# A change to a kernel

A Trainium2 kernel in raw Bass. Each change is traced through the code before it is run; then its result is given, and at the end why.

## The inputs

From the reference program:

~~~python
D_MODEL = 1024
BATCH = 1
SEQ = 4096
DEPTH = 1
D_MIX = D_MODEL
POOL_WIDTH = D_MIX // 2
RWKV_WIDTH = D_MIX - POOL_WIDTH
POOL_WINDOWS = (2, 4, 8, 16)
POOL_GROUPS = len(POOL_WINDOWS)
POOL_GROUP_DIM = POOL_WIDTH // POOL_GROUPS
RWKV_HEAD_DIM = 64
RWKV_HEADS = RWKV_WIDTH // RWKV_HEAD_DIM
DECAY_LORA = 64
ICLR_LORA = 64
GN_EPS = 64e-5
NORM_EPS = 1e-6
OFF_POOL_V = 0
OFF_POOL_G = OFF_POOL_V + POOL_WIDTH
OFF_R = OFF_POOL_G + POOL_WIDTH
OFF_K = OFF_R + RWKV_WIDTH
OFF_V = OFF_K + RWKV_WIDTH
OFF_WD = OFF_V + RWKV_WIDTH
OFF_AD = OFF_WD + DECAY_LORA
OFF_RG = OFF_AD + ICLR_LORA
D_IN_PROJ = OFF_RG + RWKV_WIDTH
SHIFT_COLS = OFF_RG - OFF_R
kernel_name = "hymba_pool_rwkv7_hybrid"
_drawn_inputs = setup_inputs
def setup_inputs(seed: int = 0) -> dict:
    key = jax.random.key(seed)
    ks = jax.random.split(key, 24)
    f = jnp.float32
    L = DEPTH
    nrm = lambda k, shp, sc: jax.random.normal(k, shp, f) * sc
    return {
        "x": jax.random.normal(ks[0], (BATCH, SEQ, D_MODEL), f),
        "c": jax.random.normal(ks[1], (BATCH, D_MODEL), f),
        "w_ada": nrm(ks[2], (L, D_MODEL, 3 * D_MODEL), D_MODEL ** -0.5),
        "b_ada": nrm(ks[3], (L, 3 * D_MODEL), 0.01),
        "norm_gain": 1.0 + nrm(ks[4], (L, D_MODEL), 0.05),
        "w_in": nrm(ks[5], (L, D_MODEL, D_IN_PROJ), D_MODEL ** -0.5),
        "pool_w": nrm(ks[6], (L, POOL_GROUPS, POOL_GROUP_DIM, POOL_GROUP_DIM), POOL_GROUP_DIM ** -0.5),
        "pool_scale": 1.0 + nrm(ks[7], (L, POOL_WIDTH), 0.1),
        "mu": jax.random.uniform(ks[8], (L, SHIFT_COLS), f),
        "w0": jax.random.uniform(ks[9], (L, RWKV_WIDTH), f, minval=-6.0, maxval=1.0),
        "w_lora_up": nrm(ks[10], (L, DECAY_LORA, RWKV_WIDTH), 0.1 * DECAY_LORA ** -0.5),
        "a0": nrm(ks[11], (L, RWKV_WIDTH), 0.1),
        "a_lora_up": nrm(ks[12], (L, ICLR_LORA, RWKV_WIDTH), 0.1 * ICLR_LORA ** -0.5),
        "k_k": 0.85 + nrm(ks[13], (L, RWKV_WIDTH), 0.05),
        "k_a": 1.0 + nrm(ks[14], (L, RWKV_WIDTH), 0.05),
        "r_k": nrm(ks[15], (L, RWKV_HEADS, RWKV_HEAD_DIM), 0.1),
        "lnx_w": 1.0 + nrm(ks[16], (L, RWKV_WIDTH), 0.05),
        "lnx_b": nrm(ks[17], (L, RWKV_WIDTH), 0.01),
        "w_out": nrm(ks[18], (L, D_MIX, D_MODEL), D_MIX ** -0.5),
        "final_gain": 1.0 + nrm(ks[19], (D_MODEL,), 0.05),
    }
def setup_inputs(seed=0):
    import zlib
    import numpy as np
    out = dict(_drawn_inputs(seed))
    spreads = {}
    factors = {'b_ada': 4.5, 'w_lora_up': 8.0, 'a0': 3.273, 'lnx_w': 3.616, 'lnx_b': 27.007}
    for name, (base, spread) in spreads.items():
        noise = np.random.default_rng([zlib.crc32(name.encode()), seed]).standard_normal(out[name].shape)
        drawn = base * np.exp(spread * noise) if base else spread * noise
        out[name] = __import__('jax').numpy.asarray(drawn.astype(out[name].dtype))
    for name, factor in factors.items():
        out[name] = (out[name] * factor).astype(out[name].dtype)
    return out
~~~

## The kernel

This version passes the check below. Parts that the changes do not touch are left out, as marked.

~~~python
from contextlib import ExitStack
import math
import concourse.bass as bass
from concourse import mybir
F32 = mybir.dt.float32
BF16 = mybir.dt.bfloat16
ALU = mybir.AluOpType
ACT = mybir.ActivationFunctionType
AX = mybir.AxisListType
P = 128
D = 1024
KT = D // P
SEQ = 4096
POOLW = 512
PT = POOLW // P
# ... lines 16 to 27 left out
J1 = T1 // P
TH = T1 // 2
KH = KT // 2
# ... lines 31 to 45 left out
for _n, _k in (("b_ada", 24), ("norm_gain", 8), ("mu", 13), ("pool_scale", 4), ("w0", 4), ("a0", 4),
               ("k_k", 4), ("k_a", 4), ("r_k", 4), ("lnx_w", 4), ("lnx_b", 4), ("c", 8)):
    ROWS[_n] = (sum(k for _, k in ROWS.values()), _k)
NROWS = sum(k for _, k in ROWS.values())
class Signal:
    def __init__(self, sem, per, start=0):
        self.sem, self.per, self.start = sem, per, start
# ... lines 53 to 57 left out
    def block(self, n):
        self.n, self.count = n, {}
# ... lines 60 to 65 left out
    def wait(self, signal, k, back=0):
        self.eng.wait_ge(signal.sem, signal.at(self.n, k - back * signal.per))
# ... lines 68 to 76 left out
def let_through(eng, gate):
    eng.sem_inc(gate, 1)
# ... lines 79 to 86 left out
def build(nc, A, out):
    h1 = nc.dram_tensor("h1_dram", (SEQ, D), F32, kind="Internal").ap()
    xt = nc.dram_tensor("xt_dram", (N2, P, KT, T2), F32, kind="Internal").ap()
    ctx = ExitStack()
    with ctx:
        def sb(name, shape, dt=F32, stack=ctx):
            return stack.enter_context(nc.sbuf_tensor(name, shape, dt))
        def sem(name, stack=ctx):
            return stack.enter_context(nc.semaphore(name))
        banks = [ctx.enter_context(nc.psum_tensor(f"banks{b}", [P, n, 512], F32)) for b, n in ((0, 2), (2, 2), (4, 1), (5, 2), (7, 1))]
        bank = [t[:, i] for t, n in zip(banks, (2, 2, 1, 2, 1)) for i in range(n)]
        step_banks = [banks[1], banks[3]]
        wts = sb("wts", [P, KT * R_COLS])
# ... lines 100 to 115 left out
        vec = sb("vec", [P, NROWS])
        mod = sb("mod", [P, 16])
        gsc = sb("gsc", [P, KT])
        sc = rows[:, 96:96 + 3 * KT].rearrange("p (a k) -> p a k", a=3)
        omu = sb("omu", [P, MIX])
        negv = sb("negv", [P, 2, NP])
        oka = sb("oka", [P, NP])
        eps = sb("eps", [P, 3])
        def v(name, t=0, n=1):
            return vec[:, ROWS[name][0] + t:ROWS[name][0] + t + n]
        junk = sb("junk", [P, D], BF16)
        W2 = ((0, 4, 0), (4, 4, 4096), (8, 4, 8192), (13, 4, 12288), (12, 1, 16384))
        def w2_group(t):
            t0, n, at = next(g for g in W2 if g[0] <= t < g[0] + g[1])
            return wts[:, at:at + KT * n * P].rearrange("p (k c) -> p k c", k=KT), t - t0
        def w2_tile(k, t):
            group, q = w2_group(t)
            return group[:, k, q * P:(q + 1) * P]
        w2_in = [sem(f"w2_in{t0}") for t0, _, _ in W2]
        small_in = sem("small_in")
        sp_gate = sem("sp_gate")
        pe_gate = sem("pe_gate")
        w_in_v = A["w_in"][0].rearrange("(k p) n -> p k n", p=P)
        w_out_v = A["w_out"][0].rearrange("(k p) n -> p k n", p=P)
        mm_ps1, sum_ready1, diff_ready1, h_ready1, yc_ready1 = (Signal(sem(n), k) for n, k in (
            ("mm_ps", 7 * PT), ("combined", 7 * PT), ("diff_ready", PT), ("h_ready", 2 * J1), ("yc_ready", 2)))
        xT_stored = sem("xT_stored")
        h_stored = sem("h_stored")
        def first_pass():
            st = ctx
            tiles = ExitStack()
            rows_in, wo1_in = sem("rows_in", st), sem("wo1_in", st)
            raw_u_in = [sem(f"raw_u_in{k}", st) for k in range(0, KT, 2)]
            raw_g_in, poolw_in = sem("raw_g_in", st), sem("poolw_in", st)
            fold_t_ps, fold_t_ok = sem("fold_t_ps", st), sem("fold_t_ok", st)
            fold_ps, fold_ok = sem("fold_ps", st), sem("fold_ok", st)
            a22_ok, wsum_ok = sem("a22_ok", st), sem("wsum_ok", st)
            ada_in = [sem(f"ada_in{k}", st) for k in range(6)]
            ada_gate_in = [sem(f"ada_gate_in{k}", st) for k in range(3)]
            ada_used, gate_used = sem("ada_used", st), sem("gate_used", st)
            consts, vec_ps, vec_ok = sem("consts", st), sem("vec_ps", st), sem("vec_ok", st)
            sc_exp, sc_ok, gsc_ok, wo1_ok = sem("sc_exp", st), sem("sc_ok", st), sem("gsc_ok", st), sem("wo1_ok", st)
            consts2, gate_ps, mod_ps = sem("consts2", st), sem("gate_ps", st), sem("mod_ps", st)
            mod_ok, dve_link, pool_link = sem("mod_ok", st), sem("dve_link", st), sem("pool_link", st)
            ada = A["w_ada"][0].rearrange("(k p) n -> p k n", p=P)
            flat_in = {"r_k": A["r_k"][0].rearrange("h d -> (h d)"), "c": A["c"][0]}
            x_in = wo2
            part = [fgain[:, i * TH:(i + 1) * TH] for i in range(3)]
            inv_cnt = rows[:, 0:PT * 16].rearrange("p (g t) -> p g t", g=PT)
            stat = rows[:, PT * 16:PT * 16 + 3 * J1].rearrange("p (a j) -> p a j", a=3)
            xT = sb("xT", [P, KT, T1], stack=tiles)
            ts = sb("ts", [P, 4, KH, TH], stack=tiles)
            u = sb("u", [P, PT, HALO + T1], stack=tiles)
            win = sb("win", [P, 3, HALO + T1], stack=tiles)
            gc = sb("gc", [P, PT, T1], stack=tiles)
            gate = sb("gate", [P, PT, T1], stack=tiles)
            yc = sb("yc", [P, PT, T1], stack=tiles)
            wo1 = sb("wo1", [P, PT, D], stack=tiles)
            xr = sb("xr", [P, J1, D], stack=tiles)
            tiles.close()
            w1 = wts[:, 0:7 * PT * KH * P].rearrange("p (g q k c) -> p g q k c", g=PT, q=7, k=KH)
            A11, A12, A22, S1, S2, S3, S4 = range(7)
            x_loaded = sem("x_loaded", st)
            xr_loaded = sem("xr_loaded", st)
            cnt_ready = sem("cnt_ready", st)
            norm_own = Signal(sem("norm_own", st), 2 * J1 + 1)
            xn_ready = Signal(sem("xn_ready", st), 1)
            xT_ps = Signal(sem("xT_ps", st), KT)
            xT_ready = Signal(sem("xT_ready", st), KT)
            t_ready = Signal(sem("t_ready", st), 4)
            p1_ready = Signal(sem("p1_ready", st), PT)
            mm_ps, sum_ready, diff_ready, h_ready, yc_ready = mm_ps1, sum_ready1, diff_ready1, h_ready1, yc_ready1
            halo_ready = Signal(sem("halo_ready", st), 1)
            gx_ready = Signal(sem("gx_ready", st), PT)
            gclamp_ready = Signal(sem("gclamp1_ready", st), PT)
            gln_own = Signal(sem("gln1_own", st), PT)
            gsig_ready = Signal(sem("gsig1_ready", st), PT)
            gate_ready = Signal(sem("gate_ready", st), PT)
            win_own = Signal(sem("win_own", st), 6)
            win_ready = Signal(sem("win_ready", st), PT)
            diff_first = Signal(sem("diff_first", st), 2 * PT)
            out_ps = Signal(sem("out_ps", st), 2 * J1)
            x_v = A["x"][0].rearrange("(n j p) d -> n p j d", p=P, j=J1)
            x_t = A["x"][0].rearrange("(m p) d -> m p d", p=P)
            h1_t = h1.rearrange("(m p) d -> m p d", p=P)
            def pick(*views):
                return [v.rearrange("p a b -> p (a b)") for v in views]
            ada_stage = pick(xT[:, 0:4, :], xT[:, 4:8, :], ts[:, 0:2].rearrange("p a k t -> p (a k) t"),
                             ts[:, 2:4].rearrange("p a k t -> p (a k) t"), gc[:, :, :], gate[:, :, :])
            ada_sum, gate_sum = yc[:, :, :].rearrange("p a b -> p (a b)"), xr[:, 0, :]
            gate_stage = [wts[:, 7 * PT * KH * P + i * D:7 * PT * KH * P + (i + 1) * D] for i in range(3)]
            raw_u = wo1[:, :, :].rearrange("p g (h c) -> p (g h) c", h=2)
            raw_g = xr[:, :, :].rearrange("p j (h c) -> p (j h) c", h=2)
            setup = u[:, :, :].rearrange("p g t -> p (g t)")
            poolw = setup[:, 0:PT * P].rearrange("p (g o) -> p g o", g=PT)
            fold_t = [setup[:, (j + 1) * 512:(j + 2) * 512] for j in range(2)]
            BANK_T, BANK_OUT = (0, 1, 2, 3), (7, 6)
            BANK_FIRST = (0, 1, 3, 4, 6, 7, 2, 1)
            FIRST_AT = (1, 3, 4, 5, 2, 6, 7)
            U2, V2, U3, C22, C11, C21, C12 = range(1, 8)
            def product_ps(g, i):
                return bank[i][:, 0:TH]
            def sync(sp, first_loads):
                def load_x(n):
                    let_through(sp, sp_gate)
                    sp.dma_start(x_in[:, :, :], rows_of(x_v, n)).then_inc(x_loaded, 16)
                def load_residual(n):
                    let_through(sp, sp_gate)
                    for j in range(J1):
                        sp.dma_start(xr[:, j], rows_of(x_t, J1 * n + j)).then_inc(xr_loaded, 16)
                def store(n):
                    for j in range(J1):
                        sp.wait_ge(h_ready.sem, h_ready.at(n, 2 * j + 2))
                        let_through(sp, sp_gate)
                        sp.dma_start(rows_of(h1_t, J1 * n + j), xr[:, j]).then_inc(h_stored, 16)
                def store_xT(n):
                    sp.wait_ge(xT_ready.sem, xT_ready.at(n, KT))
                    let_through(sp, sp_gate)
                    for j in range(J1):
                        sp.dma_start(rows_of(xt, J1 * n + j), xT[:, :, j * P:(j + 1) * P]).then_inc(xT_stored, 16)
                def next_x(n):
                    sp.wait_ge(xT_ps.sem, xT_ps.at(n, KT))
                    load_x(n + 1)
                def swap_residual(n):
                    sp.wait_ge(h_stored, n * 16 * J1)
                    load_residual(n)
                def load_w2(i):
                    t0, w, _ = W2[i]
                    let_through(sp, sp_gate)
                    sp.dma_start(w2_group(t0)[0], w_in_v[:, :, POOL_COLS + t0 * P:POOL_COLS + (t0 + w) * P]).then_inc(w2_in[i], 16)
                for name, (r0, k) in ROWS.items():
                    src = flat_in[name] if name in flat_in else A[name][0]
                    sp.dma_start(rows[r0:r0 + k, :], src.rearrange("(k p) -> k p", p=P)).then_inc(rows_in, 16)
                load_x(0)
                for k in range(KT):
# ... lines 251 to 255 left out
                for k in range(KT):
# ... lines 257 to 270 left out
                sp.wait_ge(xT_ps.sem, xT_ps.at(N1 - 1, KT))
# ... lines 272 to 276 left out
                for i, g in enumerate((2, 3)):
# ... lines 278 to 281 left out
                sp.wait_ge(xT_stored, 16 * J1 * N1)
                first_loads()
                load_w2(3)
                sp.wait_ge(sum_ready.sem, sum_ready.at(N1 - 1, 7 * PT))
# ... lines 286 to 289 left out
                sp.wait_ge(h_stored, 16 * J1 * N1)
            def tensor(pe, meanwhile):
                s = Steps(pe, None)
                def transpose_unit(n, k, b, first=False):
                    s.block(n)
                    if k == 0:
                        s.wait(xn_ready, 1)
                    if k >= len(BANK_T) and not first:
                        s.wait(xT_ready, k + 1 - len(BANK_T))
                    for j in range(J1):
                        last = nc.tensor.transpose(bank[b][:, j * P:(j + 1) * P], x_in[:, j, k * P:(k + 1) * P], ident[:, :])
                    last.then_inc(xT_ps.sem, 1)
# ... lines 302 to 305 left out
                def project_pair(n, g, first=False, second=False):
                    s.block(n)
                    low, high = xT[:, 0:KH], xT[:, KH:]
                    def free(k):
                        if g:
                            s.wait(sum_ready, 7 * (g - 1) + k)
                    if g == 0:
                        s.wait(xT_ready, KH if first else KT)
                        if not first:
                            s.wait(sum_ready, 0)
# ... lines 316 to 319 left out
                    if early:
                        s.wait(xT_ready, KT)
                        product(g, 4, A12, high[:, :, 0:TH])
                    if g == 0:
                        s.wait(t_ready, 2)
                        if first:
                            pe.wait_ge(wsum_ok, 2)
# ... lines 327 to 330 left out
                    if g == 0:
                        s.wait(t_ready, 3)
                        if first:
                            pe.wait_ge(wsum_ok, 3)
                    product(g, 3, S3, ts[:, 2])
                    free(C11)
                    if not early:
                        product(g, 4, A12, high[:, :, 0:TH])
                    if g == 0:
                        s.wait(t_ready, 4)
                        if first:
                            pe.wait_ge(a22_ok, 1)
                    free(C21)
                    product(g, 5, A22, ts[:, 3])
                    free(C12)
# ... lines 346 to 348 left out
                    elif g == 0 and first:
                        pe.wait_ge(wsum_ok, 4)
                    elif g == 0:
# ... lines 352 to 356 left out
                def gate_total():
                    pe.wait_ge(gate_used, KT)
                    s.wait(sum_ready, 7 * (PT - 2) + C12)
# ... lines 360 to 378 left out
                def out_unit(n, i, first=False, ahead=True):
# ... lines 380 to 385 left out
                    if i == 1 and ahead:
                        s.wait(sum_ready, 2 * 7 * PT)
# ... lines 388 to 391 left out
                def between(n, first=False):
                    s.block(n)
                    s.wait(sum_ready, 7 * (PT - 1) + C22)
                    for k, outs in ((0, 0), (1, 0), (2, 0), (3, 1), (4, 0), (5, 0), (6, 0), (7, 1)):
                        transpose_unit(n + 1, k, BANK_T[k % 4])
                        for _ in range(outs):
                            out_unit(n - 1, i_out[0], first)
                            i_out[0] += 1
                    while i_out[0] < 2 * J1:
                        out_unit(n - 1, i_out[0], first)
                        i_out[0] += 1
                    i_out[0] = 0
                i_out = [0]
                pe.wait_ge(rows_in, 16 * len(ROWS))
                pe.wait_ge(consts, 1)
                nc.tensor.transpose(bank[5][:, 0:NROWS], rows[0:NROWS, :], ident[0:NROWS, 0:NROWS]).then_inc(vec_ps, 1)
                pe.wait_ge(poolw_in, 16)
                turn_columns(0)
                for k in range(KT):
                    if k < KT - 1:
                        turn_columns(k + 1)
                    fold_columns(k)
                pe.wait_ge(fold_ok, KT)
                for k in range(KT - 1):
                    transpose_unit(0, k, BANK_FIRST[k], first=True)
                for q in range(4):
                    pe.wait_ge(ada_used, KT + q)
                    for j in range(4 * q, 4 * q + 4):
                        last = nc.tensor.matmul(bank[5][:, j:j + 1], ada_sum[:, j * P:(j + 1) * P], ones[:, 0:1], start=True, stop=True)
                last.then_inc(mod_ps, 1)
                s.block(0)
                s.wait(xT_ready, 2)
                transpose_unit(0, KT - 1, BANK_FIRST[KT - 1], first=True)
                project(0, first=True)
                s.block(0)
                s.wait(sum_ready, 7 * (PT - 1) + C22)
                for k in range(KT):
                    transpose_unit(1, k, BANK_T[k % 4])
                for g in range(PT):
                    if g == PT - 1:
                        gate_total()
                    project_pair(1, g, second=True)
                pe.wait_ge(wo1_ok, 2)
                between(1, first=True)
                with loop(pe, 2, N1 - 1) as n:
                    project(n)
                    between(n)
                project(N1 - 1)
                for i in range(2 * J1):
                    out_unit(N1 - 2, i)
                meanwhile()
                for i in range(2 * J1):
                    out_unit(N1 - 1, i, ahead=False)
            def scalar(act):
                s = Steps(act, norm_own)
                act.dma_start(poolw[:, :, :], A["pool_w"][0].rearrange("g i o -> i g o")).then_inc(poolw_in, 16)
                for k in range(0, KT, 2):
                    act.dma_start(raw_u[:, k:k + 2], w_in_v[:, k:k + 2, 0:POOLW]).then_inc(raw_u_in[k // 2], 16)
                nc.scalar.preload_act_table_set("natural_log_exp_and_others")
                act.wait_ge(vec_ok, 1)
                nc.scalar.activation(sc[:, 0, :], v("c", 0, 8), ACT.Exp, scale=-1.0).then_inc(sc_exp, 1)
                act.wait_ge(consts, 1)
                def late_loads():
                    act.dma_start(wo1[:, :, :], w_out_v[:, 0:PT, :]).then_inc(wo1_in, 16)
                    act.dma_start(gate_row[:, :], A["b_ada"][:, 2 * D:3 * D].partition_broadcast(P)).then_inc(small_in, 16)
                    act.dma_start(up[0:LORA, :], A["w_lora_up"][0]).then_inc(small_in, 16)
                    act.dma_start(up[LORA:P, :], A["a_lora_up"][0]).then_inc(small_in, 16)
                def square(n, j):
                    s.block(n)
                    if j == 0:
                        act.wait_ge(x_loaded, n * 16 + 16)
                    nc.scalar.activation(junk[:, :], x_in[:, j, :], ACT.Square, accum_out=stat[:, 0, j:j + 1]).then_inc(norm_own.sem, 1)
                    s.wait(norm_own, j + 1)
                def rsqrt(n):
                    s.block(n)
                    nc.scalar.activation(stat[:, 1, :], stat[:, 0, :], ACT.Ln, scale=1.0 / D, bias=eps[:, 0:1]).then_inc(norm_own.sem, 1)
                    s.wait(norm_own, J1 + 1)
                    nc.scalar.activation(stat[:, 2, :], stat[:, 1, :], ACT.Exp, scale=-0.5).then_inc(norm_own.sem, 1)
                    s.wait(norm_own, J1 + 2)
                def scale_rows(n, j):
                    s.block(n)
                    ins = nc.scalar.activation(x_in[:, j, :], x_in[:, j, :], ACT.Copy, scale=stat[:, 2, j:j + 1])
                    ins.then_inc((norm_own if j < J1 - 1 else xn_ready).sem, 1)
                    if j < J1 - 1:
                        s.wait(norm_own, J1 + 3 + j)
                    else:
                        s.wait(xn_ready, 1)
                def take_xT(n, k, b):
                    s.block(n)
                    s.wait(xT_ps, k + 1)
                    nc.scalar.activation(xT[:, k, :], bank[b][:, :], ACT.Identity, scale=gsc[:, k:k + 1],
                                         bias=mod[:, k:k + 1]).then_inc(xT_ready.sem, 1)
# ... lines 484 to 492 left out
                def take_p1(n, g, first=False):
                    s.block(n)
                    s.wait(mm_ps, 7 * g + 1)
                    if not first or g:
                        s.wait(sum_ready, 7 * (g - 1) + C11)
                    nc.scalar.activation(part[0], product_ps(g, 0), ACT.Copy).then_inc(p1_ready.sem, 1)
                def gate_exp(n, g):
                    s.block(n)
                    s.wait(sum_ready, 7 * g + C21)
# ... lines 502 to 509 left out
                    act.wait_ge(fold_t_ps, k + 1)
                    if k >= 2:
                        act.wait_ge(fold_ps, k - 1)
                    nc.scalar.activation(fold_t[k % 2], bank[k % 2][:, :], ACT.Copy).then_inc(fold_t_ok, 1)
                def take_folded(k):
                    act.wait_ge(fold_ps, k + 1)
                    nc.scalar.activation(w1[:, :, A11 if k < KH else A12, k % KH], bank[2 + k % 2][:, :].rearrange("p (g c) -> p g c", g=PT),
                                         ACT.Copy).then_inc(fold_ok, 1)
                def run(n, first=False, more=True):
                    halo(n, first)
                    for g in range(PT):
                        take_p1(n, g, first)
                        if g:
                            sigmoid(n, g - 1)
                        if more:
                            if g == 1:
                                square(n + 1, 0)
                                square(n + 1, 1)
                            elif g == 2:
                                rsqrt(n + 1)
                                scale_rows(n + 1, 0)
                            elif g == 3:
                                scale_rows(n + 1, 2)
                        if more:
                            if g == 1:
                                square(n + 1, 2)
                                square(n + 1, 3)
                            elif g == 2:
                                scale_rows(n + 1, 1)
                            elif g == 3:
                                scale_rows(n + 1, 3)
                        gate_exp(n, g)
                    if more:
                        for k in range(KT):
                            if k == 0:
                                act.wait_ge(xT_stored, (n + 1) * 16 * J1)
                            take_xT(n + 1, k, BANK_T[k % 4])
                    sigmoid(n, PT - 1)
                take_turned(0)
                for k in range(KT):
                    if k < KT - 1:
                        take_turned(k + 1)
                    take_folded(k)
                for j in range(J1):
                    square(0, j)
                rsqrt(0)
                for j in range(J1):
                    scale_rows(0, j)
                act.wait_ge(raw_g_in, 16)
                nc.scalar.activation(w1[:, :, A22], raw_g[:, KH:].rearrange("p k (g c) -> p g k c", g=PT), ACT.Copy).then_inc(a22_ok, 1)
                act.wait_ge(gsc_ok, 1)
                for k, b in enumerate(BANK_FIRST):
                    take_xT(0, k, b)
                late_loads()
                run(0, first=True)
                with loop(act, 1, N1 - 1) as n:
                    run(n)
                run(N1 - 1, more=False)
            def gpsimd(pool):
                n = [0]
                def link(ins):
                    n[0] += 1
                    ins.then_inc(pool_link, 1)
                    pool.wait_ge(pool_link, n[0])
                def band(t, pattern, base, mult, op, fill):
                    link(nc.gpsimd.affine_select(out=t, in_=t, compare_op=op, fill=fill, base=base,
                                                 pattern=pattern, channel_multiplier=mult))
                link(nc.gpsimd.memset(ident[:, :], 0.0))
                band(ident[:, :], [[-1, P]], 0, 1, ALU.not_equal, 1.0)
                link(nc.gpsimd.memset(ones[:, :], 1.0))
                for j, e in enumerate((EPS, KK_EPS, GN_EPS)):
                    link(nc.gpsimd.memset(eps[:, j:j + 1], e))
                nc.gpsimd.memset(eps[:, 0:1], EPS).then_inc(consts, 1)
                pool.wait_ge(vec_ok, 1)
                s = Steps(pool, win_own)
                for g, w in enumerate(WIN):
# ... lines 586 to 601 left out
                for w, m in ((1, pair_mask), *zip(LEVELS, level_mask)):
# ... lines 603 to 609 left out
                    link(nc.gpsimd.tensor_tensor(m[:, :], m[:, :], ident64[:, :], ALU.add))
# ... lines 611 to 613 left out
                def windows(n, first=False):
# ... lines 615 to 617 left out
                    for g, path in enumerate(((0,), (1, 2), (0, 1, 0), (1, 2, 1, 2))):
                        s.wait(sum_ready, 7 * g + C12)
                        if g == 0 and not first:
                            s.wait(diff_ready, PT, back=1)
                        elif g >= 2:
                            s.wait(diff_ready, g - 1)
                        src = u[:, g, :]
                        for i, b in enumerate(path):
                            w = 2 << i
                            ins = nc.gpsimd.tensor_tensor(win[:, b, w - 1:], src[:, w - 1:], src[:, w - 1 - w // 2:HALO + T1 - w // 2], ALU.add)
# ... lines 628 to 638 left out
            def vector(dve, meanwhile):
# ... lines 640 to 653 left out
                def weigh(k, to, stage, loaded, used):
                    dve.wait_ge(loaded[k % len(stage)], 16 * (k // len(stage) + 1))
                    w = stage[k % len(stage)]
                    if k:
                        dve.wait_ge(used, k)
                        nc.vector.scalar_tensor_tensor(out=to, in0=w, scalar=sc[:, 2, k:k + 1], in1=to, op0=ALU.mult,
                                                       op1=ALU.add).then_inc(used, 1)
# ... lines 661 to 663 left out
                link(nc.vector.tensor_scalar(omu[:, :], v("mu", 0, MIX), -1.0, 1.0, ALU.mult, ALU.add))
                link(nc.vector.tensor_scalar(negv[:, 0, :], v("w0", 0, NP), -1.0, None, ALU.mult))
                link(nc.vector.tensor_scalar(negv[:, 1, :], v("a0", 0, NP), -1.0, None, ALU.mult))
                link(nc.vector.tensor_scalar(oka[:, :], v("k_a", 0, NP), -1.0, 1.0, ALU.mult, ALU.add))
                for k in range(KT - 1):
                    weigh(k, ada_sum, ada_stage, ada_in, ada_used)
                k = KT - 1
                dve.wait_ge(ada_in[k % 6], 16 * (k // 6 + 1))
                dve.wait_ge(ada_used, k)
                for q in range(4):
                    o = slice(q * 512, (q + 1) * 512)
                    nc.vector.scalar_tensor_tensor(out=ada_sum[:, o], in0=ada_stage[k % 6][:, o], scalar=sc[:, 2, k:k + 1],
                                                   in1=ada_sum[:, o], op0=ALU.mult, op1=ALU.add).then_inc(ada_used, 1)
                raw_low, raw_high = (raw_g[:, o:o + KH].rearrange("p k (g c) -> p g k c", g=PT) for o in (0, KH))
                dve.wait_ge(raw_g_in, 16)
                nc.vector.tensor_tensor(w1[:, :, S1], raw_low, raw_high, ALU.add).then_inc(wsum_ok, 1)
                dve.wait_ge(mod_ps, 1)
                nc.vector.tensor_tensor(mod[:, :], bank[5][:, 0:16], v("b_ada", 0, 16), ALU.add).then_inc(mod_ok, 1)
                dve.wait_ge(mod_ok, 1)
                link(nc.vector.tensor_scalar_add(gsc[:, :], mod[:, 8:16], 1.0))
                nc.vector.tensor_tensor(gsc[:, :], gsc[:, :], v("norm_gain", 0, KT), ALU.mult).then_inc(gsc_ok, 1)
                def weight_sum(i):
                    out, a, b, op = ((S2, w1[:, :, S1], w1[:, :, A11], ALU.subtract), (S3, w1[:, :, A11], raw_low, ALU.subtract), (S4, w1[:, :, A12], w1[:, :, S2], ALU.subtract))[i]
                    if i == 0:
                        dve.wait_ge(fold_ok, KT)
                        dve.wait_ge(wsum_ok, 1)
                    elif i == 2:
                        dve.wait_ge(wsum_ok, 2)
                    nc.vector.tensor_tensor(w1[:, :, out], a, b, op).then_inc(wsum_ok, 1)
                def right_sum(n, i):
                    s.block(n)
                    low, high = xT[:, 0:KH], xT[:, KH:]
                    a, b = ((low[:, :, TH:], low[:, :, 0:TH]), (high[:, :, TH:], ts[:, 0]),
                            (high[:, :, TH:], low[:, :, TH:]), (high[:, :, 0:TH], ts[:, 1]))[i]
                    if i == 0:
                        s.wait(xT_ready, KH)
                    elif i == 1:
                        s.wait(xT_ready, KT)
                        s.wait(t_ready, 1)
                    elif i == 3:
                        s.wait(t_ready, 2)
                    nc.vector.tensor_tensor(ts[:, i], a, b, ALU.subtract).then_inc(t_ready.sem, 1)
                def out_weights():
                    dve.wait_ge(gate_ps, 1)
                    dve.wait_ge(small_in, 48)
                    for h in range(2):
                        link(nc.vector.tensor_tensor(gate_row[:, h * 512:(h + 1) * 512], bank[BANK_OUT[h]][:, :],
                                                     gate_row[:, h * 512:(h + 1) * 512], ALU.add))
                    dve.sem_inc(wo1_ok, 1)
# ... lines 713 to 719 left out
                def combine(n, g, step, first=False):
                    s.block(n)
                    a, i, b, after = {U2: (part[1], 1, part[0], 0), V2: (part[2], 2, part[1], U2), U3: (part[1], 3, part[1], V2),
                                      C22: (gc[:, g, TH:], 2, part[1], U3), C11: (u[:, g, HALO:HALO + TH], 4, part[0], 0),
                                      C21: (gc[:, g, 0:TH], 5, part[1], 0), C12: (u[:, g, HALO + TH:], 6, part[2], 0)}[step]
# ... lines 725 to 727 left out
                    elif step == C11 and g == 0:
                        s.wait(halo_ready, 1)
                    if after:
                        s.wait(sum_ready, 7 * g + after)
                    nc.vector.tensor_tensor(a, product_ps(g, i), b, ALU.add).then_inc(sum_ready.sem, 1)
# ... lines 733 to 755 left out
                def mixed(n, first=False):
# ... lines 757 to 759 left out
                    if not first:
                        s.wait(out_ps, 2 * J1, back=1)
# ... lines 762 to 764 left out
                def residual(n, i):
                    s.block(n)
                    j, h = divmod(i, 2)
                    if i == 0:
                        dve.wait_ge(xr_loaded, (n + 1) * 16 * J1)
                    s.wait(out_ps, i + 1)
                    o = slice(h * 512, (h + 1) * 512)
                    nc.vector.tensor_tensor(xr[:, j, o], bank[BANK_OUT[h]][:, :], xr[:, j, o], ALU.add).then_inc(h_ready.sem, 1)
                def pairs(n, first=False, second=False):
                    for g in range(PT):
# ... lines 775 to 782 left out
                        combine(n, g, C11, first)
                        if g:
                            gates(n, g - 1)
                        combine(n, g, C21, first)
                        if g:
                            differences(n, g - 1, first)
                        combine(n, g, C12, first)
                        if first:
                            if g == 0:
                                dve.wait_ge(wsum_ok, 4)
                                dve.wait_ge(a22_ok, 1)
                            for k in (2 * g, 2 * g + 1):
                                weigh(k, gate_sum, gate_stage, ada_gate_in, gate_used)
                def last_pair(n, first=False):
                    clamp(n, PT - 1)
                    gates(n, PT - 1)
                    differences(n, PT - 1, first)
                def between(n, first=False):
                    right_sum(n + 1, 0)
                    residual(n - 1, 0)
                    right_sum(n + 1, 1)
                    residual(n - 1, 1)
                    right_sum(n + 1, 2)
                    right_sum(n + 1, 3)
                    for i in range(2, 6):
                        residual(n - 1, i)
                    last_pair(n)
                    for i in range(6, 2 * J1):
                        residual(n - 1, i)
                weight_sum(0)
                right_sum(0, 0)
                right_sum(0, 1)
                weight_sum(1)
                right_sum(0, 2)
                right_sum(0, 3)
                weight_sum(2)
                pairs(0, first=True)
                for i in range(4):
                    right_sum(1, i)
                last_pair(0, first=True)
                mixed(0, first=True)
                pairs(1, second=True)
                dve.wait_ge(consts2, 1)
                for p in range(NP):
                    link(nc.vector.tensor_scalar(rk_sum[:, p], head_sum[:, :], v("r_k", p), None, ALU.mult))
                between(1)
                with loop(dve, 2, N1 - 1) as n:
                    mixed(n - 1)
                    pairs(n)
                    between(n)
                mixed(N1 - 2)
                pairs(N1 - 1)
                for i in range(2):
                    residual(N1 - 2, i)
                last_pair(N1 - 1)
                for i in range(2, 2 * J1):
                    residual(N1 - 2, i)
                mixed(N1 - 1)
                meanwhile(residual)
            return sync, tensor, scalar, gpsimd, vector
        def second_pass():
            st = ctx
            def new(name, shape, dt=F32):
                return sb(name, shape, dt, stack=st)
            def signal(name, per, start=0):
                return Signal(sem(name, st), per, start)
            hr = gate_row
            xT = [new(f"xT2{j}", [P, KT, T2]) for j in range(2)]
            mix = new("mix", [P, MIX, T2])
            prev = new("prev", [P, MIX, 1 + T2])
            rg = new("rg", [P, NP, T2])
            th = new("th", [P, T2])
            sig = new("sig", [P, 2, NP, T2])
# ... lines 856 to 884 left out
            xT_loaded = [sem(f"xT_loaded{j}", st) for j in range(2)]
            h_loaded, stored = sem("h_loaded", st), sem("stored", st)
            wo2_ready, zero_ready, zero_link, set_link = (
                sem("wo2_ready", st), sem("zero_ready", st), sem("zero_link", st), sem("set_link", st))
# ... lines 889 to 942 left out
            sum_ready = signal("sum_ready", 1)
# ... lines 944 to 964 left out
            GROUPS = [(12, 1, 0), (0, 4, 1), (4, 4, 0), (8, 4, 1), (13, 4, 0)]
            MIXED = [1, 5, 9, 13]
            SLOTS = [(gr, q, k) for gr, (_, n, _) in enumerate(GROUPS) for q in range(n) for k in (0, KT // 2)]
# ... lines 968 to 978 left out
            def sync(sp):
                def load_xT(n, par, first=False):
# ... lines 981 to 983 left out
                    sp.dma_start(xT[par][:, :, :], rows_of(xt, n)).then_inc(xT_loaded[par], 16)
# ... lines 985 to 1004 left out
            def tensor(pe):
# ... lines 1006 to 1012 left out
                def project(m, n, par, prologue=False, halves=False):
                    gr, q, k0 = SLOTS[m]
                    t0, w, b = GROUPS[gr]
                    if q == 0 and k0 == 0:
# ... lines 1017 to 1020 left out
                        elif gr > 1:
                            nx.wait(mix_ready, gr - 1)
                        elif not prologue:
# ... lines 1024 to 1026 left out
                    for k in range(k0, k0 + KT // 2):
                        last = (by_halves if halves else nc.tensor.matmul)(
                            bank[b][:, q * P:(q + 1) * P], w2_tile(k, t0 + q), xT[par][:, k, :],
                            start=(k == 0), stop=(k == KT - 1))
                    if q == w - 1 and k0:
                        last.then_inc(group_ps.sem, 1)
                def low_rank():
                    nx.wait(mix_ready, 1)
                    nx.wait(th_ready, 1)
                    for p in range(NP):
                        for i, (part, rhs) in enumerate(((slice(0, LORA), th[0:LORA, :]), (slice(LORA, P), mix[LORA:P, 12, :]))):
# ... lines 1038 to 1041 left out
                def key_norm():
                    nx.wait(kk2_ready, 1)
                    by_halves(bank[4], head_sum, rn[:, :, :].rearrange(flat)).then_inc(norm_ps.sem, 1)
# ... lines 1045 to 1131 left out
                def front(n, first=False):
# ... lines 1133 to 1140 left out
                    if first:
                        pe.wait_ge(h_ready1.sem, h_ready1.at(N1 - 1, 2 * J1))
                    else:
                        pv.wait(sum_ready, 1)
# ... lines 1145 to 1174 left out
                def back(n, first=False, ahead=True, par=0):
                    s.block(n)
                    if not first:
                        pv.block(n - 1)
                    nx.block(n + 1)
                    m = [0]
                    def fill(k=1, halves=False):
                        for _ in range(k):
                            if ahead and m[0] < len(SLOTS):
                                project(m[0], n + 1, 1 - par, halves=halves)
                                m[0] += 1
                    fill(6)
                    s.wait(bt_ready, 2)
                    inverses(fill, (lambda h: None) if first else out_half, first)
                    from_state(0, first)
                    if ahead:
                        low_rank()
                    solve(0)
                    fill(2, halves=True)
                    state_and_output(0, first)
                    fill(2, halves=True)
                    if ahead:
                        key_norm()
                    from_state(1)
                    fill(1, halves=True)
                    solve(1)
                    fill(2, halves=True)
                    state_and_output(1)
                    fill(len(SLOTS), halves=True)
                def prologue():
                    nx.block(0)
                    pe.wait_ge(sum_ready1.sem, sum_ready1.at(N1 - 1, 7 * PT))
                    for m in range(len(SLOTS)):
                        project(m, 0, 0, prologue=True)
                    low_rank()
                    key_norm()
                def blocks():
                    front(0, True)
                    back(0, True)
                    front(1)
                    back(1, par=1)
                    front(2)
                    for n in range(2, N2 - 3, 2):
                        back(n)
                        front(n + 1)
                        back(n + 1, par=1)
                        front(n + 2)
                    back(N2 - 2)
                    front(N2 - 1)
                    back(N2 - 1, ahead=False, par=1)
                    pv.block(N2 - 1)
                    variance()
                    out_half(0)
                    out_half(1)
                return prologue, blocks
            def scalar(act):
                s = Steps(act, act_own)
                hd = Steps(act, head_act)
                nx = Steps(act, None)
                pv = Steps(act, tail_act)
                def take_group(n, gr):
                    nx.block(n)
                    t0, w, b = GROUPS[gr]
                    nx.wait(group_ps, gr + 1)
                    if gr == 4:
                        nx(nc.scalar.activation(rg[:, :, :].rearrange(flat), bank[b][:, :], ACT.Copy), rg_ready, hold=False)
                        return
                    for q in range(w):
                        src = bank[b][:, q * P:(q + 1) * P]
                        t = t0 + q
                        nx(nc.scalar.activation(prev[:, t, 1:], src, ACT.Copy, scale=v("mu", t)), mix_in, hold=False)
# ... lines 1246 to 1281 left out
                def take_step(i):
                    for a in range(2):
# ... lines 1284 to 1286 left out
                        elif i < STEPS - 1:
# ... lines 1288 to 1306 left out
                def run(n, first, ahead, par):
# ... lines 1308 to 1321 left out
                    if first:
                        act.wait_ge(h_stored, 16 * J1 * N1)
# ... lines 1324 to 1386 left out
            def gpsimd(pool):
# ... lines 1388 to 1426 left out
                pool.wait_ge(xT_stored, 16 * J1 * N1)
# ... lines 1428 to 1435 left out
                pool.wait_ge(h_ready1.sem, h_ready1.at(N1 - 1, 2 * J1))
# ... lines 1437 to 1442 left out
                pool.sem_inc(zero_ready, 1)
                each_block(pool, run)
            def vector(dve):
# ... lines 1446 to 1450 left out
                def shift(n, i):
                    nx.block(n)
                    t0, w, _ = GROUPS[i]
# ... lines 1454 to 1456 left out
                    for q in range(w):
                        t = t0 + q
                        ins = nc.vector.scalar_tensor_tensor(out=mix[:, t], in0=bank[b][:, q * P:(q + 1) * P], scalar=omu[:, t:t + 1],
                                                             in1=prev[:, t, 0:T2], op0=ALU.mult, op1=ALU.add)
                        if q == w - 1:
                            nx(ins, mix_ready)
                def tanh():
# ... lines 1464 to 1466 left out
                    hd(nc.vector.tensor_scalar(th[0:LORA, :], th[0:LORA, :], 2.0, -1.0, ALU.mult, ALU.add), th_ready)
# ... lines 1468 to 1472 left out
                def decay_sum():
                    hd.wait(sig_ready, 1)
                    hd(nc.vector.tensor_tensor_scan(G[:, :, :].rearrange(flat), restart[:, :], sig[:, 0].rearrange(flat), 0.0,
                                                    ALU.mult, ALU.add), G_ready)
                def decay_ahead():
                    hd(nc.vector.tensor_tensor(egx[:, :, :], G[:, :, :], sig[:, 0], ALU.subtract), gprev_ready, hold=False)
                def new_key():
                    hd.wait(sig_ready, 2)
                    for p in range(NP):
                        hd(nc.vector.tensor_scalar(t2[:, p], sig[:, 1, p], v("k_a", p), oka[:, p:p + 1], ALU.mult, ALU.add), hold=(p == NP - 1))
# ... lines 1483 to 1494 left out
                def group_scale(par):
# ... lines 1496 to 1499 left out
                    for p in range(NP):
                        pv(nc.vector.scalar_tensor_tensor(out=Y[:, p], in0=Y[:, p], scalar=v("lnx_b", p), in1=bonus[par][:, p],
                                                          op0=ALU.add, op1=ALU.add), hold=(p == NP - 1))
                def group_gate():
                    pv(nc.vector.tensor_tensor(Y[:, :, :], Y[:, :, :], rgate[:, :, :], ALU.mult), y2_ready)
                def residual(n, h):
# ... lines 1506 to 1510 left out
                    fn(nc.vector.tensor_tensor(hr[:, h * 512:(h + 1) * 512], bank[(4, 7)[h]][:, :], hr[:, h * 512:(h + 1) * 512], ALU.add), h_ready)
# ... lines 1512 to 1521 left out
                def state_sum(j):
                    s.wait(s_ps, j + 1)
                    for e in range(2):
                        h = half(e)
                        s(nc.vector.tensor_tensor(stmp[h], per_head(bank[7][h, 0:256]), SV[e][h], ALU.add),
                          sum_ready if e and j else None, hold=bool(e) or j > 0)
# ... lines 1528 to 1558 left out
                def run(n, first, ahead, par):
# ... lines 1560 to 1581 left out
                    for j in range(NC):
# ... lines 1583 to 1587 left out
                        for e in range(2):
                            h = half(e)
                            s(nc.vector.tensor_tensor(AI[h, :, j, :, 0], SM[j][e][h, :, 0].rearrange("q (a p) t -> q a p t", a=2),
                                                      ident64[h, :].unsqueeze(1).unsqueeze(1).broadcast_to([HD, 2, 2, HD]), ALU.add),
                              hold=bool(e and j))
                    if first:
                        dve.wait_ge(h_stored, 16 * J1 * N1)
# ... lines 1595 to 1644 left out
                def prologue(first_residual):
# ... lines 1646 to 1654 left out
                    dve.sem_inc(wo2_ready, 1)
# ... lines 1656 to 1684 left out
        first, second = first_pass(), second_pass()
        with nc.Block() as block:
            @block.sync
            def _(sp):
# ... lines 1689 to 1692 left out
            def _(pe):
# ... lines 1694 to 1697 left out
            def _(act):
# ... lines 1699 to 1701 left out
            def _(pool):
# ... lines 1703 to 1705 left out
            def _(dve):
# ... lines 1707 to 1726 left out
~~~

## The check

Each version is built for the chip and then run in the instruction-level simulator with its race detector on. The run must end, and the outputs must be finite and agree with the reference within bounds. A version can fail by a data race, a semaphore race, a deadlock, NaN or inf, wrong values, a read of memory that it has not written, or a refusal by the build. The simulator fills memory that was never written with NaN and refuses most reads of bytes that still belong to an earlier tile.

## Change 1, to the kernel above

~~~diff
--- before.py
+++ after.py
@@ -149,7 +149,7 @@
             raw_g_in, poolw_in = sem("raw_g_in", st), sem("poolw_in", st)
             fold_t_ps, fold_t_ok = sem("fold_t_ps", st), sem("fold_t_ok", st)
             fold_ps, fold_ok = sem("fold_ps", st), sem("fold_ok", st)
-            a22_ok, wsum_ok = sem("a22_ok", st), sem("wsum_ok", st)
+            a22_ok, wsum_ok, seam_ok = sem("a22_ok", st), sem("wsum_ok", st), sem("seam_ok", st)
             ada_in = [sem(f"ada_in{k}", st) for k in range(6)]
             ada_gate_in = [sem(f"ada_gate_in{k}", st) for k in range(3)]
             ada_used, gate_used = sem("ada_used", st), sem("gate_used", st)
@@ -210,6 +210,7 @@
             poolw = setup[:, 0:PT * P].rearrange("p (g o) -> p g o", g=PT)
             fold_t = [setup[:, (j + 1) * 512:(j + 2) * 512] for j in range(2)]
             BANK_T, BANK_OUT = (0, 1, 2, 3), (7, 6)
+            BANK_SEAM = (0, 1, 2, 3, 7, 4, 5, 6)
             BANK_FIRST = (0, 1, 3, 4, 6, 7, 2, 1)
             FIRST_AT = (1, 3, 4, 5, 2, 6, 7)
             U2, V2, U3, C22, C11, C21, C12 = range(1, 8)
@@ -425,8 +426,11 @@
                 project(0, first=True)
                 s.block(0)
                 s.wait(sum_ready, 7 * (PT - 1) + C22)
-                for k in range(KT):
-                    transpose_unit(1, k, BANK_T[k % 4])
+                for k, b in enumerate(BANK_SEAM):
+                    if k >= 5:
+                        s.block(0)
+                        s.wait(sum_ready, 7 * (PT - 1) + (C11, C21, C12)[k - 5])
+                    transpose_unit(1, k, b, first=True)
                 for g in range(PT):
                     if g == PT - 1:
                         gate_total()
@@ -543,7 +547,14 @@
                         for k in range(KT):
                             if k == 0:
                                 act.wait_ge(xT_stored, (n + 1) * 16 * J1)
-                            take_xT(n + 1, k, BANK_T[k % 4])
+                            if not first:
+                                take_xT(n + 1, k, BANK_T[k % 4])
+                            elif k < 5:
+                                take_xT(1, k, BANK_SEAM[k])
+                        if first:
+                            act.wait_ge(seam_ok, 3)
+                            for _ in range(3):
+                                act.sem_inc(xT_ready.sem, 1)
                     sigmoid(n, PT - 1)
                 take_turned(0)
                 for k in range(KT):
@@ -817,6 +828,13 @@
                 right_sum(0, 3)
                 weight_sum(2)
                 pairs(0, first=True)
+                dve.wait_ge(xT_stored, 16 * J1)
+                for k in range(5, KT):
+                    s.block(1)
+                    s.wait(xT_ps, k + 1)
+                    nc.vector.tensor_scalar(xT[:, k, :], bank[BANK_SEAM[k]][:, :], gsc[:, k:k + 1], mod[:, k:k + 1], ALU.mult,
+                                            ALU.add).then_inc(seam_ok, 1)
+                dve.wait_ge(seam_ok, 3)
                 for i in range(4):
                     right_sum(1, i)
                 last_pair(0, first=True)
~~~

### Trace

1. Diff, hunk by hunk.
 - Hunk 1 adds semaphore `seam_ok`.
 - Hunk 2 adds `BANK_SEAM = (0, 1, 2, 3, 7, 4, 5, 6)`.
 - Hunk 3 (PE): block 1's eight transposes go to eight different banks, with `first=True`. Units 5, 6 and 7 first wait for block 0's C11, C21 and C12 of pair 3.
 - Hunk 4 (ACT): in the first run only, ACT evacuates k = 0..4, waits `seam_ok` 3 and adds 1 to `xT_ready` three times.
 - Hunk 5 (DVE): after `pairs(0)`, DVE waits `xT_stored`, evacuates k = 5..7 into `xT`, counts `seam_ok` and waits 3.

2. Does a seam transpose overwrite a bank still being read? `combine` reads `product_ps(g, i)`, which is `bank[i]`. U2 uses bank 1, V2 and C22 use bank 2, U3 uses bank 3, C11 bank 4, C21 bank 5, C12 bank 6. `take_p1` reads bank 0 before U2 can use `part[0]`. The wait for 7·3+4 = 25 precedes units 0..3. Units 5, 6, 7 wait 26, 27, 28 and write banks 4, 5, 6. Each matches the reader just counted.

3. Bank 7 for unit 4: its printed earlier use is block 0's unit 5 (`BANK_FIRST[5] = 7`), emptied by `take_xT(0, 5, 7)`. U2's use of the product banks starts only after `project_pair(0, 0)`, which waits `t_ready`, and t step 1 waits all eight `xT_ready`. `gate_total`, which uses the later output banks, is issued at pair 3 of block 1. No reader of bank 7 is left at unit 4.

4. With `first=True` the wait `s.wait(xT_ready, k + 1 - len(BANK_T))` disappears. It guarded reuse of four banks; eight distinct banks have no reuse. The next writers of banks 0..6 are `project_pair(1, 0)`, which waits `s.wait(xT_ready, KT)`, that is 16. All sixteen increments must be in, including the three relayed after DVE's reads. That holds for banks 4, 5 and 6 too.

5. Does DVE write `xT[:, 5:8]` while block 0 is still read there? The store is covered by `dve.wait_ge(xT_stored, 16 * J1)`: four DMAs of 16, and block 1's store cannot begin before `xT_ready` 16, so 64 means all four landed. PE's block 0 products precede the transposes in program order, and the Trainium skill's TensorE page says matmuls complete in program order; `xT_ps` of k+1 covers them. `right_sum(0, ...)` fed those products through `t_ready`, so those reads are complete. Closed.

6. Operands: `tensor_scalar` takes one PSUM tensor input, fp32, writes SBUF fp32, and has two fp32 [P, 1] scalars. That is legal on VectorE. `mult` by `gsc` then `add` of `mod` equals the Identity activation's scale and bias. Was DVE's own write of `gsc` complete before this read? DVE never waits `gsc_ok` in the printed lines, but ACT does before `take_xT(0, ...)`, and DVE's `right_sum(0, 0)` waits the resulting `xT_ready`. The order is transitive. `xT` high columns read by `right_sum(1, 1)` follow `dve.wait_ge(seam_ok, 3)`.

7. Cycle check. PE unit 7 needs DVE's 28th sum, which lies inside `pairs(0)`, before DVE's new waits. Unit 0 needs `xn_ready` of block 1, which ACT issues at g = 3 before `gate_exp(0, 3)`. ACT's `seam_ok` wait needs DVE, PE and the store of block 0. `sigmoid(0, 3)` follows ACT's relays, while DVE needs it only in `last_pair`, after `right_sum(1, ...)`. The relay finishes before that. No cycle in the printed lines; SP's lines 251 to 270 are left out, though ACT already depended on the same store.

8. Count on `xT_ready`. It stands at 8 after block 0. Block 1 adds five by activation completion (9..13) and three by `act.sem_inc(xT_ready.sem, 1)`, giving 16, so later blocks keep their targets. Waits at 16 (PE, SP, `right_sum(1, 1)`) need every increment, whatever the order, and the three relays follow `act.wait_ge(seam_ok, 3)`. Those are sound.

9. The partial wait is different. `right_sum(1, 0)` has `s.wait(xT_ready, KH)`, target 8+4 = 12, and reads `low = xT[:, 0:KH]`, k = 0..3. Can 12 be reached without the activations for k = 0..3? The three `sem_inc` are not attached to an activation. The Trainium skill's PSUM page says a semaphore operation is a sequencer instruction, which waits for earlier ones to be dispatched, not completed; an increment there is no completion signal.

10. Does `act.wait_ge(seam_ok, 3)` imply that ACT's five activations are complete? `seam_ok` comes from DVE after `xT_ps` 6, 7, 8; PE's seam transposes no longer wait on `xT_ready`, and the DVE code names no ACT completion of block 1. `take_xT` has no wait on its own increment, unlike `square` with `s.wait(norm_own, j + 1)`. So 8 + one activation + three relays = 12 is permitted while `xT[:, 1:4]` is still being written.

11. Likelihood in time: after C21, ACT has `gate_exp` and five copies of 512 columns, about 3 µs. DVE has `differences(0, 2)`, C12, two 1024-wide `weigh` steps and three evacuations, more than that. On the likely schedule the five activations finish first and values come out right. What remains is the ambiguity of the wait at 12, met by either set of increments. The printed `dve.sem_inc(wo1_ok, 1)`, which marks finished work, comes after `link` has waited for the work.

12. Remaining places: `ACT` overwriting `xT` in block 2 is after `seam_ok`; `x_in` reload waits `xT_ps` 16; no tensor is added, so no space question.

13. Weighing: banks, values and cycles close. The open fault is the wait for 12 on `xT_ready`, which relays and activations can meet in different mixes. A checker that treats one engine's increments as ordered would accept it, so the forecast is a semaphore race with real doubt.

Verdict before the run: it fails with a semaphore race (chance of passing: 45 in 100).

### Result

The version failed with a semaphore race.

~~~text
SemaphoreRace: DVE (I-20194) waits for semaphore $160 xT_ready >= 12, which can be met by Activation (I-18273) (incremented it to 9), Activation (I-18275) (incremented it to 10), Activation (I-18277) (incremented it to 11), Activation (I-18279) (incremented it to 12) and also by Activation (I-18273) (incremented it to 9), Activation (I-18275) (incremented it to 10), Activation (I-18283) (incremented it to 14), Activation (I-18284) (incremented it to 15): on hardware the wait may pass after either.
~~~

## Trying a fix

Steps 9 and 10 found it. The DVE wait for 12 is `right_sum(1, 0)`; 18273 to 18279 are the four low copies, and 18283 and 18284, reaching 14 and 15, are two relays. Before relaying, ACT must wait until its five copies have brought `xT_ready` to 13.

~~~diff
--- before.py
+++ after.py
@@ -554,4 +554,5 @@
                         if first:
                             act.wait_ge(seam_ok, 3)
+                            s.wait(xT_ready, 5)
                             for _ in range(3):
                                 act.sem_inc(xT_ready.sem, 1)
~~~

The last `take_xT(1, 4, ...)` leaves `s` at block 1, so the new wait asks for 8 + 5 = 13. Only the five copies can supply that before the relays, which then come after every increment that the wait for 12 counts. The total stays 16. The copies need nothing from the relays, so no cycle arises. The remaining risk is a fault in the left-out lines, such as a bank use, that the first message hid. Chance of passing: 88 in 100.

The patched version passed the check.

The run confirms that the relays' order was the fault; the patched version was not run on a chip. The patch cures it and keeps the change. "ACT must wait until its five copies" is too strong: four, count 12, would serve `right_sum(1, 0)`. The extra order is that the relays also wait for k = 4. Another place to mend is that wait, raised to `KT` for block 1.

## Why change 1 failed

The deciding rule is on the Trainium skill's PSUM page: a semaphore increment on the sequencer follows dispatch, not completion. Before the change all eight increments of a block were attached to `take_xT`, and block 1's transposes from k = 4 waited on `xT_ready`. By that rule a chip could read old columns too; that was not run.

The trace in hindsight. Steps 9 and 10 decided it. The message prints a milder mix, two activations plus two relays, than step 10's "8 + one activation + three relays = 12"; both add up, and the printed one does not refute the other. The result settles step 13's doubt: the checker does not take ACT's `sem_inc` as following its activations. Step 11's durations are estimates and were not timed. Step 2's order for `part[0]`, step 3's bank 7, part of step 7 and step 11's last sentence, since the vector engine's `link` is not printed, rest on left-out lines; the first run stopped at the race, and the patched version, which keeps the change and those lines, showed no fault there.

To carry over. When part of a counted hand-over moves to another engine and is relayed with a bare `sem_inc`, test every partial wait on that semaphore: a relay that follows only dispatch can fill the count for attached increments that have not landed. An increment that the wait does not count, bare or attached, is safe when it is ordered after the wait or after the increments that the wait counts; it races only when it is ordered after neither.
